# A change to a kernel

A Trainium2 kernel in raw Bass. Each change is traced through the code before it is run; then its result is given, and at the end why.

## The inputs

From the reference program:

~~~python
D_MODEL = 1024
BATCH = 1
SEQ = 1024
DEPTH = 2
DEC_BATCH = 1
DEC_SEQ = 64
PAST_LEN = 1024
CHUNK = 64
D_MIX = D_MODEL
A_WIDTH = D_MIX // 2
A_BLOCKS = 8
A_BLOCK_W = A_WIDTH // A_BLOCKS
CONV_W = 4
LRU_C = 8.0
B_HEAD_DIM = 64
B_WIDTH = D_MIX // 4
B_HEADS = B_WIDTH // B_HEAD_DIM
IDX_HEADS = 8
IDX_DIM = 32
TOPK_MAX = 256
C_HALF = 32
C_HEAD_DIM = 2 * C_HALF
C_WIDTH = D_MIX // 4
C_HEADS = C_WIDTH // C_HEAD_DIM
Q_BLOCK = 128
EPS = 1e-6
IN_SIZES = (A_WIDTH, A_WIDTH, B_WIDTH, B_WIDTH, B_WIDTH, B_WIDTH, IDX_HEADS * IDX_DIM, IDX_DIM, IDX_HEADS,
            C_WIDTH, C_WIDTH, C_WIDTH, C_WIDTH)
D_IN = sum(IN_SIZES)
kernel_name = 'hybrid_rglru_dsa_diffattn_stream_step'
~~~

The reference program's inputs, by name, type and shape:

~~~text
x_prompt: float32 [1, 1024, 1024]
x_sample: float32 [1, 64, 1024]
cache_a_conv: float32 [2, 1, 3, 512]
state_a_h: float32 [2, 1, 512]
cache_b_k: float32 [2, 1, 1024, 4, 64]
cache_b_v: float32 [2, 1, 1024, 4, 64]
cache_b_kidx: float32 [2, 1, 1024, 32]
cache_c_k: float32 [2, 1, 1024, 4, 64]
cache_c_v: float32 [2, 1, 1024, 4, 64]
norm_pre: float32 [2, 1024]
norm_post: float32 [2, 1024]
w_in: float32 [2, 1024, 3368]
w_out: float32 [2, 1024, 1024]
a_conv_w: float32 [2, 4, 512]
a_conv_b: float32 [2, 512]
a_rg_w: float32 [2, 8, 64, 64]
a_rg_b: float32 [2, 512]
a_in_w: float32 [2, 8, 64, 64]
a_in_b: float32 [2, 512]
a_lambda: float32 [2, 512]
c_lam_q1: float32 [2, 32]
c_lam_k1: float32 [2, 32]
c_lam_q2: float32 [2, 32]
c_lam_k2: float32 [2, 32]
c_subln: float32 [2, 64]
~~~

## The kernel

This version passes the check below. Parts that the changes do not touch are left out, as marked.

~~~python
import concourse.bass as bass
from concourse import mybir
from contextlib import ExitStack
DEPTH = 2
P = 128
DM = 1024
KT = DM // P
NPR, NSA = 1024, 64
N = NPR + NSA
NT = 9
SAMPLE = NT - 1
PAST = 1024
AW = 512
AJ = AW // P
TAPS = 4
AXW = (TAPS - 1) + NPR + (TAPS - 1) + NSA
ACW = AXW - (TAPS - 1)
AS0 = NPR + TAPS - 1
HB, DB = 4, 64
HC, DC = 4, 64
CHALF = 32
HI, DI = 8, 32
TOPK = 256
EPS = 1e-6
LRU_C = 8.0
BW = 256
UW = 256
BANK = 512
LOWEST = -3.4028234663852886e38
MASKED = -1e30
UNITS = ["iq", "ik", "ax0", "ax1", "cq", "bq", "ag0", "ag1", "ck", "bk", "bv", "bg", "cg", "cv"]
RING = 2
C_CONVW, C_CONVB, C_RB, C_IB, C_LAM, C_BUF, C_H0 = 0, 16, 20, 24, 28, 32, 44
C_GPRE, C_INIT, C_LAMV, C_SUB = 48, 56, 58, 58 + 4 * CHALF
C_N = C_SUB + DC
def rows(t):
    return P if t < SAMPLE else NSA
def width(t):
    return P * (t + 1) if t < SAMPLE else PAST + NSA
def pieces(w):
    return [(c, min(BANK, w - c)) for c in range(0, w, BANK)]
def even_pieces(w):
    n = -(-w // BANK)
    return [(w // n * i, BANK * i, w // n) for i in range(n)]
TOKENS = [(0, 384), (384, 384), (768, 320)]
FBANKS = 4
GATE = [(0, 364), (364, 364), (728, 363)]
TMG = [(0, 2), (2, 4), (4, 6), (6, 8), (8, 9)]
GATES_AT = [3, 5, 7, 9]
ROOT_AT = 14
SCORED = [t for t in range(NT) if width(t) > TOPK]
SC0, _at = {}, 0
for _t in SCORED:
    SC0[_t] = _at
    _at += width(_t)
SCW = _at
IXW = SCW // 2 + N
ORDER = [7, SAMPLE, 6, 0, 1, 2, 3, 4, 5]
BITS = 31
SPLITS = [6, 2, BITS - 8]
SHARED = 10
ACT_TILES = [6, 7, SAMPLE]
DVE_TILES = [t for t in SCORED if t not in ACT_TILES]
ND = len(DVE_TILES)
NS = len(SCORED)
COUNTS_AT = [3, 4, 4, 5, 6, 6, 7, 8, 8, 9]
FIRST_PROJ = 3
QUOTA = {0: 3, 1: 3, 2: 3, 3: 3, 4: 2, 5: 2, 6: 1}
YTR = 2
LAST_ROWS = [("tm", "cv", 3), ("tm", "cv", 4)]
def units_of(t, kind):
    return 2 if (t, kind) == (SAMPLE, "B") else 4
ATT = [(t, kind, h) for t in ORDER for kind in "CB" for h in range(units_of(t, kind))]
NTH = [ORDER.index(t) for t, _, _ in ATT]
FIRST = [NTH.index(n) for n in range(NT)] + [len(ATT)]
FIRST_B = [FIRST[n] + 4 for n in range(NT)]
def maps_of(i):
    t, kind, _ = ATT[i]
    return 2 if kind == "C" and t != SAMPLE else 1
def last_map(n, kind):
    i = (FIRST_B[n] if kind == "C" else FIRST[n + 1]) - 1
    return ("qk", i, maps_of(i) - 1)
def proj_steps(t):
    return KT if t == SAMPLE else 2 * KT
def schedule():
    units = ATT
    steps = []
    waiting = []
    finish = []
    hold = [FIRST[ORDER.index(SAMPLE) + 1] + FIRST_PROJ]
    def qk(i):
        return [("qk", i, m) for m in range(maps_of(i))]
    def take(i, most):
        new = []
        while waiting and most and i >= hold[0]:
            n, q = waiting.pop(0)
            new.append(("proj", n, q))
            most -= 1
            if q == proj_steps(ORDER[n]) - 1:
                new.append(("square", n))
                finish.append(n)
                hold[0] = i + 2
        return new
    steps += qk(0) + LAST_ROWS
    for i, (t, kind, h) in enumerate(units):
        nk = -(-width(t) // P)
        groups = [("tr", i, g) for g in range(-(-nk // 4))]
        nxt = qk(i + 1) if i + 1 < len(units) else []
        rows_now = [("rows", finish.pop(0))] if finish else []
        quota = QUOTA.get(t, 0)
        pv = [("pv", i - 1)] if i else []
        steps += nxt[:1]
        if len(groups) == 1:
            steps += take(i, 1) + pv + rows_now + nxt[1:] + take(i, quota - 1) + groups
        else:
            steps += rows_now + nxt[1:] + take(i, 1) + groups[:1] + take(i, quota - 1) + pv + groups[1:]
        n = NTH[i]
        if i - FIRST[n] == YTR and n:
            steps.append(("ytr", n - 1))
            waiting += [(n - 1, q) for q in range(proj_steps(ORDER[n - 1]))]
    last = len(units)
    hold[0] = last
    steps.append(("pv", last - 1))
    steps += [("rows", n) for n in finish]
    while waiting:
        hold[0] = last
        new = take(last, 2 * KT)
        steps += new + ([("rows", new[-1][1])] if new[-1][0] == "square" else [])
    steps.append(("ytr", NT - 1))
    waiting += [(NT - 1, q) for q in range(proj_steps(ORDER[-1]))]
    hold[0] = last
    new = take(last, 2 * KT)
    steps += new + [("rows", NT - 1)]
    return steps
def front():
    def mm(u, s, p):
        return [("mm", u, s, p, k) for k in range(KT)]
    steps = [("xt", 0), ("xt", 1), ("xt", 2)] + mm("iq", 0, 0) + [("xt", 3)] + mm("iq", 1, 0)
# ... lines 139 to 142 left out
    def after_piece(done):
        new = []
        if done in GATES_AT:
            j = GATES_AT.index(done)
            new += [("ga", j, g, p) for g in range(2) for p in range(3)]
        if done == ROOT_AT:
            new.append(("root",))
        return new
# ... lines 151 to 180 left out
KPIECES = [(u, s, p) for u in ("ck", "bk") for s in range(2) for p in range(len(TOKENS))]
STAGE = 384
STEPS = schedule()
FRONT = front()
STACKED = [n for n in range(NT) if ORDER[n] != SAMPLE]
PAD_C_AT = [FIRST_B[n] if ORDER[n] != SAMPLE else FIRST[n] + 1 for n in range(NT - 1)] + [None]
MAPS = [s for s in STEPS if s[0] == "qk"]
SLOT = {k: n for n, k in enumerate(MAPS)}
RINGJOB = {k: n for n, k in enumerate([("fm",) + s[1:4] if s[0] == "mm" else s for s in FRONT + LAST_ROWS
                                       if s[0] in ("ga", "tm") or (s[0] == "mm" and s[4] == 0)])}
XJOB = {k: n for n, k in enumerate([s for s in FRONT if s[0] in ("xt", "iw", "iqs", "ix", "ixr")])}
UNIT_END = {u: ("fm", u, 1, 2) for u in UNITS[:10]} | {u: ("tm", u, len(TMG) - 1) for u in UNITS[10:]}
UNIT_END["ik"] = ("fm", "ik", 0, 1)
IKW = N // 4
TJOB = {k: n for n, k in enumerate([s for s in STEPS if s[0] in ("tr", "ytr")])}
def groups_of(i):
    return -(-(-(-width(ATT[i][0]) // P)) // 4)
def build(nc, x0, w_in, acst, gate_w, npost, w_out, ckT, kidxT, vcache,
          y, o_k, o_ik, o_v, o_conv, o_h):
    f32, bf16, i32, u16 = mybir.dt.float32, mybir.dt.bfloat16, mybir.dt.int32, mybir.dt.uint16
    ALU = mybir.AluOpType
    ACT = mybir.ActivationFunctionType
    X = mybir.AxisListType.X
    ctx = ExitStack()
    with ctx:
        f32r = mybir.dt.float32r
        room = [nc.sbuf_base]
        def region(name, cols):
            at = (room[0] + 31) // 32 * 32
            room[0] = at + 4 * cols
            return nc.alloc_sbuf_tensor_at(name, [P, cols], f32, offset=at), at
        def rounded(name, cols, at):
            return nc.alloc_sbuf_tensor_at(name, [P, cols], f32r, offset=at)
        def sb(name, cols, dt=f32):
            at = (room[0] + 31) // 32 * 32
            room[0] = at + cols * (2 if dt == bf16 else 4)
            return nc.alloc_sbuf_tensor_at(name, [P, cols], dt, offset=at)
# ... lines 218 to 243 left out
        qk = r_qk[:, :].rearrange("p (c n) -> p c n", c=8)
# ... lines 245 to 285 left out
        ex = [r_sc[:, b * N:(b + 1) * N] for b in range(4)]
# ... lines 287 to 315 left out
        lamjunk = r_q1[:, 0:CHALF]
        sub2 = sb("sub2", DC)
        ps = ctx.enter_context(nc.psum_tensor("ps", [P, 8 * BANK], f32))
        slot_ap = [ps[:, 0:3 * BANK], ps[:, 3 * BANK:6 * BANK]]
        tbank = ps[:, 6 * BANK:7 * BANK]
        obank = ps[:, 7 * BANK:7 * BANK + 2 * DC]
        mixb = ps[:, 2 * BANK:4 * BANK].rearrange("p (s b) -> p s b", s=2)
        SEMS = []
        def sem(name):
            s = ctx.enter_context(nc.semaphore(name))
            SEMS.append(s)
            return s
        ring_filled = [sem("ring_filled%d" % b) for b in range(FBANKS)]
# ... lines 329 to 334 left out
        o_filled, o_drained = sem("o_filled"), sem("o_drained")
        mix_filled, mix_drained = sem("mix_filled"), sem("mix_drained")
        x_in = [sem("x_in%d" % t) for t in range(NT)]
        cst_in, wg_zero, wg_in = sem("cst_in"), sem("wg_zero"), sem("wg_in")
# ... lines 339 to 362 left out
        negm_ready, comb_ready = sem("negm_ready"), sem("comb_ready")
# ... lines 364 to 369 left out
        setup = ctx.enter_context(nc.semaphore("setup"))
        bits_made = ctx.enter_context(nc.semaphore("bits_made"))
        diag_made = ctx.enter_context(nc.semaphore("diag_made"))
# ... lines 373 to 409 left out
                pool.wait_ge(diag_made, 2)
                for h in range(2):
                    nc.gpsimd.tensor_copy(diag2[0:NSA, NSA * h:NSA * (h + 1)], diagm[0:NSA, 0:NSA])
        def on_slot(key, w=3 * BANK, r=P):
            slot = slot_ap[SLOT[key] % 2][0:r, :]
            if ATT[key[1]][0] != SAMPLE and SLOT[key] % 2:
                slot = slot[:, BANK:]
            return slot[:, 0:min(w, slot.shape[1])]
        def wait_filled(eng, key):
            n = SLOT[key]
            eng.wait_ge(filled[n % 2], n // 2 + 1)
        def wait_drained(eng, key):
            n = SLOT[key]
            eng.wait_ge(drained[n % 2], n // 2 + 1)
        def drains(ins, key):
            return ins.then_inc(drained[SLOT[key] % 2], 1)
        def on_ring(key, w=BANK, r=P):
            b = RINGJOB[key] % FBANKS
            return ps[0:r, BANK * b:BANK * b + w]
        def wait_ring_filled(eng, key):
            n = RINGJOB[key]
            eng.wait_ge(ring_filled[n % FBANKS], n // FBANKS + 1)
        def wait_ring_drained(eng, key):
            n = RINGJOB[key]
            eng.wait_ge(ring_drained[n % FBANKS], n // FBANKS + 1)
        def drains_ring(ins, key):
            return ins.then_inc(ring_drained[RINGJOB[key] % FBANKS], 1)
        def wait_unit(eng, u, s):
            for p in range(len(TOKENS)):
                wait_ring_drained(eng, ("fm", u, s, p))
        def on_x(key, w=2 * BANK, r=P):
            b = FBANKS + 2 * (XJOB[key] % 2)
            return ps[0:r, BANK * b:BANK * b + w]
        def wait_x_filled(eng, key):
            n = XJOB[key]
            eng.wait_ge(x_filled[n % 2], n // 2 + 1)
        def wait_x_drained(eng, key):
            n = XJOB[key]
            eng.wait_ge(x_drained[n % 2], n // 2 + 1)
        def drains_x(ins, key):
            return ins.then_inc(x_drained[XJOB[key] % 2], 1)
        def tokens_ready(eng):
            for key in list(RINGJOB)[-FBANKS:]:
                wait_ring_drained(eng, key)
        def sample_v(kt, kind, h):
            n = 2 * DB if kind == "B" else DB
            col = (0 if kind == "B" else BW) + n * h
            if kt < PAST // P:
                return vc[:, kt, col:col + n], P
            col = {"B": 0, "C": 2}[kind] * BW + n * h
            return vg[0:NSA, SAMPLE, col:col + n], NSA
        def evac_pT(eng, copy, i, g):
            r, w = P, width(ATT[i][0])
            eng.wait_ge(t_filled, TJOB[("tr", i, g)] + 1)
            if i >= 2 and g == 0:
                eng.wait_ge(o_filled, i - 1)
            k0, k1 = 4 * g, min(4 * g + 4, w // P)
            src = tbank.rearrange("p (c n) -> p c n", c=4)
            ins = None
            if k1 > k0:
                ins = copy(pT[i % 2][:, k0:k1, 0:r], src[:, 0:k1 - k0, 0:r])
            if w % P and k1 < 4 * g + 4 and k1 == w // P:
                ins = copy(pT[i % 2][0:w % P, k1, 0:r], src[0:w % P, k1 - k0, 0:r])
            ins.then_inc(t_drained, 1)
        def combine(dve, link, i, f):
            t, kind, h = ATT[i]
            r, w = P, width(t)
            vec = nc.vector
            for m in range(maps_of(i)):
                wait_drained(dve, ("qk", i, m))
            d = [den[0:r, (f + m) % 4:(f + m) % 4 + 1] for m in range(2)]
            rr = [rden[0:r, 2 * (i % 2) + m:2 * (i % 2) + m + 1] for m in range(2)]
            if kind == "B":
                vec.reciprocal(rr[0], d[0]).then_inc(comb_ready, 1)
                return
            if t == SAMPLE:
                link(vec.reciprocal(rr[0], d[0]))
                r1 = rr[0][NSA:P, :]
                vec.tensor_tensor(r1, r1, nlam[NSA:P, :], ALU.mult).then_inc(comb_ready, 1)
                return
            vec.reciprocal(rr[0], d[0])
            link(vec.reciprocal(rr[1], d[1]))
            cf = mixc[0:r, i % 2:i % 2 + 1]
            link(vec.tensor_scalar(cf, d[0], rr[1], nlam[0:r, :], ALU.mult, ALU.mult))
            e0, e1 = ex[2 * (i % 2)][0:r, 0:w], ex[2 * (i % 2) + 1][0:r, 0:w]
            vec.scalar_tensor_tensor(e0, e1, cf, e0, ALU.mult, ALU.add).then_inc(comb_ready, 1)
        def divide(dve, i, link):
            t, kind, h = ATT[i]
            n, r = NTH[i], rows(t)
            vec = nc.vector
            dve.wait_ge(o_filled, i + 1)
            if n >= 2 and kind == "C" and h == 0:
                dve.wait_ge(t_filled, TJOB[("ytr", n - 2)] + 1)
            if kind == "C" and h == 0 and n >= 1:
                dve.wait_ge(y_ready, 2 * n - 1)
            col = (BW if kind == "C" else 0) + DC * h * (4 // units_of(t, kind))
            yy = yt[n % 2][0:r, col:col + DC]
            rr = rden[:, 2 * (i % 2):2 * (i % 2) + 1]
            if t < SAMPLE:
                vec.tensor_scalar(yy, obank[:, 0:DC], rr, None, ALU.mult).then_inc(o_drained, 1)
            elif kind == "C":
                link(vec.tensor_scalar(ysq[NSA:P, :], obank[NSA:P, 0:DC], rr[NSA:P, :], None, ALU.mult))
                link(vec.tensor_copy(ysq[0:NSA, :], ysq[NSA:P, :]))
                vec.scalar_tensor_tensor(yy, obank[0:NSA, 0:DC], rr[0:NSA, :], ysq[0:NSA, :], ALU.mult,
                                         ALU.add).then_inc(o_drained, 1)
            else:
                link(vec.tensor_scalar(ysq[NSA:P, :], obank[NSA:P, DC:2 * DC], rr[NSA:P, :], None, ALU.mult))
                link(vec.tensor_copy(yt[n % 2][0:NSA, col + DC:col + 2 * DC], ysq[NSA:P, :]))
                vec.tensor_scalar(yy, obank[0:NSA, 0:DC], rr[0:NSA, :], None, ALU.mult).then_inc(o_drained, 1)
            dve.wait_ge(o_drained, i + 1)
            if kind == "C":
                vec.scalar_tensor_tensor(ysq[0:r, :], yy, 1.0 / DC, yy, ALU.mult, ALU.mult,
                                         accum_out=msc[0:r, h:h + 1]).then_inc(yh_ready, 1)
        for layer in range(DEPTH):
            x_from = y if layer else x0
            with nc.Block() as block:
                @block.sync
                def _(sp):
                    def load_x(t):
                        r0 = P * t
                        sp.dma_start(xt[t][0:rows(t), :], x_from[r0:r0 + rows(t), :]).then_inc(x_in[t], 16)
                    def load_unit(u):
                        if u >= RING:
                            wait_ring_filled(sp, UNIT_END[UNITS[u - RING]])
                        sp.dma_start(ring[u % RING], w_in[layer, u]).then_inc(w_ready[u % RING], 16)
# ... lines 535 to 566 left out
                    def cross_c(n):
                        r = rows(ORDER[n])
                        for half, ready in zip(qc, (qc_hi, qc_lo)):
                            sp.wait_ge(ready, 4 * STACKED.index(n) + 4)
                            for g in range(2):
                                for m in range(2):
                                    p0, p1 = DB * g + CHALF * m, DB * (1 - g) + CHALF * m
                                    sp.dma_start(half[p1:p1 + CHALF, g, m, :, 0:r].bitcast(f32),
                                                 half[p0:p0 + CHALF, g, m, :, 0:r].bitcast(f32))\
                                      .then_inc(qc_in, 16)
                    def cross_b(n):
                        r = rows(ORDER[n])
                        for half, ready in zip(qb, (qb_hi, qb_lo)):
                            sp.wait_ge(ready, 2 * STACKED.index(n) + 2)
                            for g in range(2):
                                sp.dma_start(half[DB * (1 - g):DB * (2 - g), g, :, 0:r].bitcast(f32),
                                             half[DB * g:DB * (g + 1), g, :, 0:r].bitcast(f32)).then_inc(qb_in, 16)
# ... lines 584 to 603 left out
                    last = max(i for i, (t, _, _) in enumerate(ATT) if t == SAMPLE)
                    def finish(n):
                        t = ORDER[n]
                        r, r0 = rows(t), P * t
                        if n >= 1:
                            sp.wait_ge(res_ready, n)
                        sp.dma_start(xres[0:r, :], x_from[r0:r0 + r, :]).then_inc(xres_in, 16)
                    def store(n):
                        t = ORDER[n]
                        r, r0 = rows(t), P * t
                        sp.wait_ge(res_ready, n + 1)
                        sp.dma_start(y[r0:r0 + r, :], res[0:r, :]).then_inc(y_stored, 16)
# ... lines 616 to 618 left out
                    for s in STEPS:
# ... lines 620 to 625 left out
                        elif s == ("pv", last):
                            sp.wait_ge(o_filled, last + 1)
                            sp.dma_start(wo, w_out[layer]).then_inc(wo_in, 16)
                        elif s[0] == "rows":
# ... lines 630 to 636 left out
                def _(pool):
                    steps = [0]
                    def link(ins):
                        steps[0] += 1
                        ins.then_inc(pool_step, 1)
                        pool.wait_ge(pool_step, steps[0])
# ... lines 643 to 705 left out
                    def pad_c(n):
# ... lines 707 to 723 left out
                        for g in range(4):
                            rg = slice(CHALF * g, CHALF * (g + 1))
                            nc.gpsimd.tensor_copy(qc[0][rg, g // 2, g % 2, :, 0:r],
                                                  qk[rg, QK0["cq"]:QK0["cq"] + 2, cols]).then_inc(qc_hi, 1)
                            pool.wait_ge(qc_hi, 4 * len(before) + g + 1)
                        for g in range(4):
# ... lines 730 to 735 left out
                    def pad_b(n):
# ... lines 737 to 752 left out
                        for g in range(2):
                            rg = slice(DB * g, DB * (g + 1))
                            nc.gpsimd.tensor_copy(qb[0][rg, g, :, 0:r],
                                                  qk[rg, QK0["bq"]:QK0["bq"] + 2, cols]).then_inc(qb_hi, 1)
                            pool.wait_ge(qb_hi, 2 * len(before) + g + 1)
                        for g in range(2):
# ... lines 759 to 765 left out
                    for s in STEPS:
# ... lines 767 to 804 left out
                        elif s[0] == "rows":
                            n = s[1]
                            r = rows(ORDER[n])
                            pool.wait_ge(mix_drained, n + 1)
                            pool.wait_ge(xres_in, 16 * (n + 1))
                            nc.gpsimd.tensor_tensor(res[0:r, :], res[0:r, :], xres[0:r, :], ALU.add)\
                              .then_inc(res_ready, 1)
                @block.scalar
                def _(act):
# ... lines 814 to 821 left out
                    act.wait_ge(lam_s, 2)
                    nc.scalar.activation(lams[:, 2:4], lams[:, 0:2], ACT.Exp).then_inc(lam_e, 1)
                    act.wait_ge(sp_e, 1)
                    nc.scalar.activation(spt[:, 1, :], spt[:, 0, :], ACT.Exp, scale=-1.0).then_inc(sp_e, 1)
                    def evac_fm(u, s, p):
                        key = ("fm", u, s, p)
# ... lines 828 to 878 left out
                    def weights_out():
                        key = ("iw",)
                        wait_x_filled(act, key)
                        nc.scalar.activation(sm[:, 32:32 + SAMPLE * HI], on_x(key, SAMPLE * HI), ACT.Copy)
                        drains_x(nc.scalar.activation(sm[0:NSA, 32 + SAMPLE * HI:32 + NT * HI],
                                                      on_x(key, NT * HI)[0:NSA, SAMPLE * HI:NT * HI], ACT.Copy), key)
                    def stack_out(t, half):
                        key = ("iqs", t, half)
                        r = rows(t)
                        wait_x_filled(act, key)
                        if t in SCORED[2:] and half == 0:
                            wait_x_filled(act, ("ix", SCORED[SCORED.index(t) - 2], HI - 1))
                        src = on_x(key).rearrange("p (g n) -> p g n", g=2)[:, :, 0:2 * r]\
                            .rearrange("p g (c n) -> p g c n", c=2)
                        drains_x(nc.scalar.activation(iqs4[SCORED.index(t) % 2][:, 2 * half:2 * half + 2, :, 0:r], src,
                                                      ACT.Copy), key)
# ... lines 895 to 910 left out
                    def gate_out(j, g, p):
# ... lines 912 to 927 left out
                        act.wait_ge(cvl_done, j + 1)
                        nc.scalar.activation(ax[j][:, 0:ACW], tw[b], ACT.Exp, scale=nsp8[:, j:j + 1]).then_inc(ez_ready, 1)
                        act.wait_ge(ez_ready, j + 1)
                        nc.scalar.activation(tw[b], tw[b], ACT.Tanh, scale=sp4[:, j:j + 1]).then_inc(tanh_ready, 1)
                    def rows_out(u, g):
                        key = ("tm", u, g)
                        t0, t1 = TMG[g]
                        wait_ring_filled(act, key)
                        if u == UNITS[10] and g == 0:
                            act.wait_ge(ya_ready, AJ)
                            act.wait_ge(hl_ready, 1)
                        c = VG0[u] * BW
                        fn = ACT.Silu if u[1] == "g" else ACT.Copy
                        if t0 == SAMPLE:
                            for j in range(2):
                                cj = c + BW // 2 * j
                                ins = nc.scalar.activation(vg[0:NSA, SAMPLE, cj:cj + BW // 2],
                                                           on_ring(key, BW // 2)[NSA * j:NSA * (j + 1), :], fn)
                            drains_ring(ins, key)
                            return
                        src = on_ring(key, (t1 - t0) * BW).rearrange("p (t n) -> p t n", n=BW)
                        drains_ring(nc.scalar.activation(vg[:, t0:t1, c:c + BW], src, fn), key)
                    def count_out(b):
                        act.wait_ge(cand_ready, b + 1)
                        for t in ACT_TILES:
                            c, r = SCORED.index(t), rows(t)
                            nc.scalar.activation(unsel[t][0:r, :], sc[t][0:r, :], ACT.Sign, scale=-1.0,
                                                 bias=cb.bitcast(f32)[0:r, c:c + 1],
                                                 accum_out=cnt[0:r, c:c + 1]).then_inc(act_counted, 1)
# ... lines 957 to 973 left out
                            rows_out(s[1], s[2])
                        elif s[0] == "count":
                            count_out(s[1])
                    act.wait_ge(sel_ready, len(SCORED))
                    nmap = 0
                    for s in STEPS:
                        if s[0] == "qk":
                            i, m = s[1], s[2]
                            r, w = P, width(ATT[i][0])
                            c = nmap % 4
                            act.wait_ge(negm_ready, nmap + 1)
                            if i >= 2:
                                last = TJOB[("tr", i - 2, groups_of(i - 2) - 1)]
                                act.wait_ge(t_filled, last + 1)
                            ins = nc.scalar.activation(ex[2 * (i % 2) + m][0:r, 0:w], on_slot(s, w, r), ACT.Exp,
                                                       bias=negm[0:r, c:c + 1], accum_out=den[0:r, c:c + 1])
                            drains(ins, s)
                            nmap += 1
                        elif s[0] == "tm":
                            rows_out(s[1], s[2])
                        elif s[0] == "tr" and ATT[s[1]][1] == "C":
                            i, g = s[1], s[2]
                            evac_pT(act, nc.scalar.copy, i, g)
                        elif s[0] == "ytr":
                            n = s[1]
                            t = ORDER[n]
                            r = rows(t)
                            act.wait_ge(t_filled, TJOB[s] + 1)
                            src = tbank.rearrange("p (c n) -> p c n", c=4)[:, :, 0:r]
                            dst = yT4[:, t, :, 1, :, 0:r]
                            nc.scalar.activation(dst, src.rearrange("p (a c) n -> p a c n", a=2), ACT.Copy)\
                              .then_inc(t_drained, 1)
                        elif s[0] == "square":
                            n = s[1]
                            r = rows(ORDER[n])
                            act.wait_ge(mix_filled, n + 1)
                            if n >= 1:
                                act.wait_ge(sso_ready, n)
                            if n >= 2:
                                act.wait_ge(rso_ready, n - 1)
                            if ORDER[n] == SAMPLE:
                                act.wait_ge(y_stored, 16 * n)
                                nc.scalar.activation(res2[0:r, 1, :], mixb[NSA:P, 1, :], ACT.Copy).then_inc(half_out, 1)
                                nc.scalar.activation(mixsq2[0:r, 0, :], mixb[0:r, 0, :], ACT.Square,
                                                     accum_out=sso[0:r, n % 2:n % 2 + 1])
                                act.wait_ge(half_out, 1)
                                nc.scalar.activation(mixsq2[0:r, 1, :], res2[0:r, 1, :], ACT.Square,
                                                     accum_out=sso2[0:r, :]).then_inc(sso_ready, 1)
                                continue
                            nc.scalar.activation(mixsq2[0:r, :, :], mixb[0:r, :, :], ACT.Square,
                                                 accum_out=sso[0:r, n % 2:n % 2 + 1]).then_inc(sso_ready, 1)
                @block.vector
                def _(dve):
                    steps = [0]
                    def link(ins):
                        steps[0] += 1
                        ins.then_inc(dve_step, 1)
                        dve.wait_ge(dve_step, steps[0])
# ... lines 1032 to 1041 left out
                    def scale_x(t):
                        r = rows(t)
                        dve.wait_ge(rs_ready, t + 1)
                        vec.tensor_scalar(xt[t][0:r, :], xt[t][0:r, :], rsx[0:r, t:t + 1], None,
                                          ALU.mult).then_inc(xs_ready, 1)
# ... lines 1047 to 1143 left out
                    def count(bound, tiles, op=ALU.is_ge):
                        for t in tiles:
                            c = SCORED.index(t)
                            b = bound if isinstance(bound, float) else bound[0:rows(t), c:c + 1]
                            ins = vec.tensor_scalar(unsel[t][0:rows(t), :], sc[t][0:rows(t), :], b, None,
                                                    op, ALU.add, accum_out=cnt[0:rows(t), c:c + 1])
                        return ins
# ... lines 1151 to 1162 left out
                    link(vec.scalar_tensor_tensor(cb, v, bits[:, 0:1], smask, ALU.bitwise_or, ALU.bitwise_xor))
                    def search(first, rounds):
                        for b in range(first, first + rounds):
                            link(count(cb.bitcast(f32), SCORED))
                            link(vec.tensor_scalar(kb, cnt, float(TOPK), float(2 ** (BITS - 1 - b)),
                                                   ALU.is_lt, ALU.mult))
                            if b + 1 < BITS:
                                link(vec.scalar_tensor_tensor(cb, kb, bits[:, b + 1:b + 2], cb,
                                                              ALU.bitwise_or, ALU.bitwise_xor))
                            else:
                                link(vec.tensor_tensor(cb, cb, kb, ALU.bitwise_xor))
                    def search_shared(first, rounds):
                        for n in range(rounds):
                            b = first + n
# ... lines 1177 to 1255 left out
                    dve.wait_ge(lam_ready, 1)
                    first = {i: MAPS.index(("qk", i, 0)) for i in range(len(ATT))}
                    nmap = 0
                    for s in STEPS:
                        if s[0] == "qk":
                            i, m = s[1], s[2]
                            r, w = P, width(ATT[i][0])
                            c = nmap % 4
                            if m == 0 and i >= 1:
                                combine(dve, link, i - 1, first[i - 1])
                            wait_filled(dve, s)
                            if nmap >= 4:
                                wait_drained(dve, MAPS[nmap - 4])
                            vec.tensor_reduce(negm[0:r, c:c + 1], on_slot(s, w, r), X, ALU.max, negate=True)\
                               .then_inc(negm_ready, 1)
                            nmap += 1
                        elif s[0] == "tr":
                            i, g = s[1], s[2]
                            if g == 0 and i == len(ATT) - 1:
                                combine(dve, link, i, first[i])
                            if ATT[i][1] == "B":
                                evac_pT(dve, vec.tensor_copy, i, g)
                            if g == 0 and i >= 1:
                                divide(dve, i - 1, link)
                        elif s[0] == "pv" and s[1] == len(ATT) - 1:
                            divide(dve, s[1], link)
                        elif s[0] == "rows":
                            n = s[1]
                            r = rows(ORDER[n])
                            dve.wait_ge(rso_ready, n + 1)
                            if n == 0:
                                dve.wait_ge(gpost_in, 16)
                            else:
                                dve.wait_ge(y_stored, 16 * n)
                            if ORDER[n] == SAMPLE:
                                for j, src in enumerate((mixb[0:r, 0, :], res2[0:r, 1, :])):
                                    ins = vec.scalar_tensor_tensor(res2[0:r, j, :], src, rso[0:r, n % 2:n % 2 + 1],
                                                                   gpost2[0:r, j, :], ALU.mult, ALU.mult)
                                ins.then_inc(mix_drained, 1)
                                continue
                            vec.scalar_tensor_tensor(res2[0:r, :, :], mixb[0:r, :, :],
                                                            rso[0:r, n % 2:n % 2 + 1], gpost2[0:r, :, :],
                                                     ALU.mult, ALU.mult).then_inc(mix_drained, 1)
                @block.tensor
                def _(pe):
                    def wait_free(key):
                        n = SLOT[key]
                        if n >= 2:
                            pe.wait_ge(drained[n % 2], n // 2)
                    def fills(ins, key):
                        ins.then_inc(filled[SLOT[key] % 2], 1)
                    def wait_ring_free(key):
                        n = RINGJOB[key]
                        if n >= FBANKS:
                            pe.wait_ge(ring_drained[n % FBANKS], n // FBANKS)
                    def fills_ring(ins, key):
                        ins.then_inc(ring_filled[RINGJOB[key] % FBANKS], 1)
                    def wait_x_free(key):
                        n = XJOB[key]
                        if n >= 2:
                            pe.wait_ge(x_drained[n % 2], n // 2)
                    def fills_x(ins, key):
                        ins.then_inc(x_filled[XJOB[key] % 2], 1)
                    def transpose_x(t):
                        r = rows(t)
                        key = ("xt", t)
                        wait_x_free(key)
                        pe.wait_ge(xs_ready, t + 1)
                        for k in range(KT):
                            ins = nc.tensor.transpose(on_x(key)[:, P * k:P * k + r], xt[t][0:r, P * k:P * (k + 1)],
                                                      ident[0:r, 0:r])
                        fills_x(ins, key)
                    def unit_in(u):
                        n = UNITS.index(u)
                        pe.wait_ge(w_ready[n % RING], 16 * (n // RING + 1))
                        return ring[n % RING]
# ... lines 1332 to 1358 left out
                    def head_weights():
                        key = ("iw",)
                        for p in range(2):
                            wait_ring_drained(pe, ("fm", "ik", 0, p))
                        wait_x_free(key)
                        for t in range(NT):
                            ins = nc.tensor.transpose(on_x(key)[0:rows(t), HI * t:HI * (t + 1)],
                                                      iwT[:, P * t:P * t + rows(t)], ident[0:HI, 0:HI])
                        fills_x(ins, key)
                    def stack(t, half):
                        key = ("iqs", t, half)
                        r = rows(t)
                        wait_x_free(key)
                        for g in (2 * half, 2 * half + 1):
                            rg = slice(DI * g, DI * (g + 1))
                            b0 = BANK * (g % 2)
                            for n, m in enumerate((selh, sell)):
                                ins = nc.tensor.matmul(on_x(key)[:, b0:b0 + 2 * r], m[rg, :],
                                                       iq3[n][rg, :, P * t:P * t + r], start=(n == 0), stop=(n == 1))
                        fills_x(ins, key)
                    def index(t, h):
                        key = ("ix", t, h)
                        if h == 0:
                            wait_x_drained(pe, ("iqs", t, 0))
                            wait_x_drained(pe, ("iqs", t, 1))
                        wait_x_free(key)
                        q = iqs4[SCORED.index(t) % 2][:, h % 4, h // 4, :]
                        keys = iks if t < SAMPLE else ikcs
                        for c0, b0, cn in even_pieces(min(width(t), PAST)):
                            ins = nc.tensor.matmul(on_x(key)[:, b0:b0 + cn], q, keys[:, c0:c0 + cn], start=True, stop=True)
                        fills_x(ins, key)
                    def index_rest():
                        key = ("ixr",)
                        wait_x_free(key)
                        for h in range(HI):
                            q = iqs4[SCORED.index(SAMPLE) % 2][:, h % 4, h // 4, :]
                            ins = nc.tensor.matmul(on_x(key)[:, NSA * h:NSA * (h + 1)], q, iks[:, NPR:N],
                                                   start=True, stop=True)
                        fills_x(ins, key)
                    def gates(j, g, p):
                        key = ("ga", j, g, p)
                        c0, cn = GATE[p]
                        if (j, g, p) == (0, 0, 0):
                            pe.wait_ge(wg_in, 32)
                        if (g, p) == (0, 0):
                            pe.wait_ge(conv_done, j + 1)
                        wait_ring_free(key)
                        fills_ring(nc.tensor.matmul(on_ring(key, cn), wg[:, j, g, :], ac[j][:, c0:c0 + cn],
                                                    start=True, stop=True), key)
# ... lines 1408 to 1455 left out
                    for s in STEPS:
                        if s[0] == "qk":
                            i, m = s[1], s[2]
                            t, kind, h = ATT[i]
                            r, w = P, width(t)
                            if t == SAMPLE and not seen_sample:
                                pe.wait_ge(kc_in, 32)
                                seen_sample = True
                            wait_free(s)
                            n = NTH[i]
                            if h == 0 and m == 0:
                                if t == SAMPLE:
                                    pe.wait_ge(qs_ready, 1 if kind == "C" else 2)
                                elif kind == "C":
                                    pe.wait_ge(qc_in, 16 * 8 * (STACKED.index(n) + 1))
                                else:
                                    pe.wait_ge(qb_in, 16 * 4 * (STACKED.index(n) + 1))
                            g, c = h % 2, h // 2 if units_of(t, kind) == 4 else h
                            cc = (2 if kind == "C" else 0) + c
                            masked = unsel.get(t) if kind == "B" else None
                            if masked is not None:
                                pe.wait_ge(sel_ready, SCORED.index(t) + 1)
                            for c0, cn in pieces(w):
                                out = on_slot(s)[0:r, c0:c0 + cn]
                                diag = t < SAMPLE and c0 + cn == w and masked is None
                                more = diag or masked is not None
                                if t == SAMPLE:
                                    q = (qsc[:, g, c, :, :] if kind == "C" else qsb[:, c, :, :])\
# ... lines 1484 to 1513 left out
                        elif s[0] == "pv":
# ... lines 1515 to 1531 left out
                            ins.then_inc(o_filled, 1)
                        elif s[0] == "ytr":
                            n = s[1]
                            t = ORDER[n]
                            r = rows(t)
                            pe.wait_ge(t_drained, TJOB[s])
# ... lines 1538 to 1540 left out
                                                          yt[n % 2][0:r, P * c:P * (c + 1)], ident[0:r, 0:r])
                            ins.then_inc(t_filled, 1)
                        elif s[0] == "proj":
                            n, part = s[1], s[2]
                            t = ORDER[n]
                            r = rows(t)
                            if part == 0:
                                if n:
                                    pe.wait_ge(mix_drained, n)
                                else:
                                    last = FIRST[ORDER.index(SAMPLE) + 1] - 1
                                    wait_drained(pe, ("qk", last, 0))
                                    wait_drained(pe, ("qk", last - 1, 0))
                                pe.wait_ge(t_drained, TJOB[("ytr", n)] + 1)
                            if n == 0 and part == 0:
                                pe.wait_ge(wo_in, 16)
                                pe.wait_ge(ya_ready, AJ)
                            k = part % KT
                            yk = ag[:, k, P * t:P * t + r] if k < AJ else yTb[k - AJ][t][:, 0:r]
                            if t == SAMPLE:
                                for j in range(2):
                                    ins = nc.tensor.matmul(mixb[NSA * j:NSA * (j + 1), j, :], yk,
                                                           wo[:, k, BANK * j:BANK * (j + 1)],
                                                           start=(k == 0), stop=(k == KT - 1))
                            else:
                                half = part // KT
                                ins = nc.tensor.matmul(mixb[:, half, :], yk, wo[:, k, BANK * half:BANK * (half + 1)],
                                                       start=(k == 0), stop=(k == KT - 1))
                            if part == proj_steps(t) - 1:
# ... lines 1570 to 1573 left out
def kernel(x_prompt, x_sample, cache_a_conv, state_a_h, cache_b_k, cache_b_v, cache_b_kidx, cache_c_k, cache_c_v,
# ... lines 1575 to 1580 left out
    L = DEPTH
# ... lines 1582 to 1589 left out
    def cols(name):
        a, n = col[name]
        return w[..., a:a + n]
    units = []
# ... lines 1594 to 1600 left out
    def channels(a, n):
        return np.asarray(a).reshape(L, n, AJ, P).transpose(0, 3, 1, 2)
# ... lines 1603 to 1614 left out
    def heads_first(a):
        return np.asarray(a).reshape(L, PAST, 2, P).transpose(0, 3, 2, 1)
# ... lines 1617 to 1632 left out
    args = [nc.dram_tensor(n, a.shape, mybir.dt.float32, kind="ExternalInput").ap() for n, a in arrays.items()]
    args += [nc.dram_tensor(n, s, mybir.dt.float32, kind="ExternalOutput").ap() for n, s in outs.items()]
# ... lines 1635 to 1643 left out
    def group(g):
        s = slice(0, NPR) if g == 0 else slice(NPR, N)
        return [c(o_conv[g]), c(o_h[g]), c(o_k[0][:, None, s]), c(o_v[0][:, None, s]), c(o_ik[:, None, s]),
                c(o_k[1][:, None, s]), c(o_v[1][:, None, s])]
    return tuple([c(y[None, 0:NPR]), c(y[None, NPR:N])] + group(0) + group(1))
~~~

## The check

Each version is built for the chip and then run in the instruction-level simulator with its race detector on. The run must end, and the outputs must be finite and agree with the reference within bounds. A version can fail by a data race, a semaphore race, a deadlock, NaN or inf, wrong values, a read of memory that it has not written, or a refusal by the build. The simulator fills memory that was never written with NaN and refuses most reads of bytes that still belong to an earlier tile.

## Change 1, to the kernel above

~~~diff
--- before.py
+++ after.py
@@ -67,6 +67,8 @@
 FIRST_PROJ = 3
 QUOTA = {0: 3, 1: 3, 2: 3, 3: 3, 4: 2, 5: 2, 6: 1}
 YTR = 2
+NARROW_MIX = (1, 3)
+NARROW_END = 7
 LAST_ROWS = [("tm", "cv", 3), ("tm", "cv", 4)]
 def units_of(t, kind):
     return 2 if (t, kind) == (SAMPLE, "B") else 4
@@ -82,51 +84,80 @@
     return ("qk", i, maps_of(i) - 1)
 def proj_steps(t):
     return KT if t == SAMPLE else 2 * KT
+def mix_place(n):
+    return 1 if n in NARROW_MIX else 2 if n == NT - 2 else 0
+def same_place(n):
+    return [m for m in range(n) if mix_place(m) == mix_place(n)]
 def schedule():
     units = ATT
     steps = []
     waiting = []
     finish = []
     hold = [FIRST[ORDER.index(SAMPLE) + 1] + FIRST_PROJ]
-    def qk(i):
-        return [("qk", i, m) for m in range(maps_of(i))]
+    begun = [0]
+    def scores(i):
+        new = []
+        if begun[0] <= i < len(units):
+            begun[0] = i + 1
+            if i:
+                new.append(("comb", i - 1))
+            for m in range(maps_of(i)):
+                new += [("qk", i, m), ("exp", i, m)]
+        return new
     def take(i, most):
         new = []
         while waiting and most and i >= hold[0]:
-            n, q = waiting.pop(0)
+            n, q = waiting[0]
+            if n >= NT - 2 and i < len(units):
+                break
+            waiting.pop(0)
             new.append(("proj", n, q))
             most -= 1
             if q == proj_steps(ORDER[n]) - 1:
                 new.append(("square", n))
-                finish.append(n)
-                hold[0] = i + 2
+                late = 1 if width(units[min(i, len(units) - 1)][0]) > BANK else 2
+                finish.append((i + late, n))
+                if mix_place(n + 1) == mix_place(n):
+                    hold[0] = i + late + 1
         return new
-    steps += qk(0) + LAST_ROWS
+    steps += scores(0) + LAST_ROWS
     for i, (t, kind, h) in enumerate(units):
         nk = -(-width(t) // P)
         groups = [("tr", i, g) for g in range(-(-nk // 4))]
-        nxt = qk(i + 1) if i + 1 < len(units) else []
-        rows_now = [("rows", finish.pop(0))] if finish else []
+        rows_now = [("rows", finish.pop(0)[1])] if finish and finish[0][0] <= i else []
         quota = QUOTA.get(t, 0)
-        pv = [("pv", i - 1)] if i else []
-        steps += nxt[:1]
+        pv = [("pv", i - 1), ("div", i - 1)] if i else []
+        n = NTH[i]
+        ytr = []
+        if i - FIRST[n] == YTR and n:
+            ytr = [("ytr", n - 1)]
+        nxt = scores(i + 1)
+        if not nxt:
+            nxt = [("comb", i)]
         if len(groups) == 1:
-            steps += take(i, 1) + pv + rows_now + nxt[1:] + take(i, quota - 1) + groups
+            steps += nxt[:3] + take(i, 1) + pv + rows_now + nxt[3:] + ytr + take(i, quota - 1) + groups
+        elif t == SAMPLE or (True and kind == "B"):
+            steps += nxt
+            steps += rows_now + ytr + take(i, 1) + groups[:1]
+            ahead = []
+            if i + 2 < len(units) and maps_of(i + 1) == maps_of(i + 2) == 1:
+                ahead = [("qk", i + 2, 0), ("exp", i + 2, 0)]
+                begun[0] = i + 3
+            steps += ahead[:1] + take(i, quota - 1) + (groups[1:2] + pv if ahead else pv + groups[1:2])
+            steps += groups[2:] + ahead[1:]
         else:
-            steps += rows_now + nxt[1:] + take(i, 1) + groups[:1] + take(i, quota - 1) + pv + groups[1:]
-        n = NTH[i]
-        if i - FIRST[n] == YTR and n:
-            steps.append(("ytr", n - 1))
+            steps += rows_now + nxt + ytr + take(i, 1) + groups[:1] + take(i, quota - 1) + pv + groups[1:]
+        if ytr:
             waiting += [(n - 1, q) for q in range(proj_steps(ORDER[n - 1]))]
     last = len(units)
     hold[0] = last
-    steps.append(("pv", last - 1))
-    steps += [("rows", n) for n in finish]
+    steps += [("pv", last - 1), ("div", last - 1)]
+    steps += [("rows", n) for _, n in finish]
     while waiting:
         hold[0] = last
         new = take(last, 2 * KT)
-        steps += new + ([("rows", new[-1][1])] if new[-1][0] == "square" else [])
-    steps.append(("ytr", NT - 1))
+        steps += new + ([("rows", new[-1][1])] if new[-1][0] == "square" and new[-1][1] < NT - 2 else [])
+    steps += [("ytr", NT - 1), ("rows", NT - 2)]
     waiting += [(NT - 1, q) for q in range(proj_steps(ORDER[-1]))]
     hold[0] = last
     new = take(last, 2 * KT)
@@ -319,7 +350,8 @@
         slot_ap = [ps[:, 0:3 * BANK], ps[:, 3 * BANK:6 * BANK]]
         tbank = ps[:, 6 * BANK:7 * BANK]
         obank = ps[:, 7 * BANK:7 * BANK + 2 * DC]
-        mixb = ps[:, 2 * BANK:4 * BANK].rearrange("p (s b) -> p s b", s=2)
+        banks = ps[:, :].rearrange("p (s b) -> p s b", b=BANK)
+        mixbs = [banks[:, 2:4, :], banks[:, 4:6, :], banks[:, 0:2, :]]
         SEMS = []
         def sem(name):
             s = ctx.enter_context(nc.semaphore(name))
@@ -413,7 +445,7 @@
         def on_slot(key, w=3 * BANK, r=P):
             slot = slot_ap[SLOT[key] % 2][0:r, :]
             if ATT[key[1]][0] != SAMPLE and SLOT[key] % 2:
-                slot = slot[:, BANK:]
+                slot = slot[:, BANK:] if width(ATT[key[1]][0]) > BANK else ps[0:r, BANK:2 * BANK]
             return slot[:, 0:min(w, slot.shape[1])]
         def wait_filled(eng, key):
             n = SLOT[key]
@@ -977,7 +1009,7 @@
                     act.wait_ge(sel_ready, len(SCORED))
                     nmap = 0
                     for s in STEPS:
-                        if s[0] == "qk":
+                        if s[0] == "exp":
                             i, m = s[1], s[2]
                             r, w = P, width(ATT[i][0])
                             c = nmap % 4
@@ -985,9 +1017,9 @@
                             if i >= 2:
                                 last = TJOB[("tr", i - 2, groups_of(i - 2) - 1)]
                                 act.wait_ge(t_filled, last + 1)
-                            ins = nc.scalar.activation(ex[2 * (i % 2) + m][0:r, 0:w], on_slot(s, w, r), ACT.Exp,
+                            ins = nc.scalar.activation(ex[2 * (i % 2) + m][0:r, 0:w], on_slot(("qk", i, m), w, r), ACT.Exp,
                                                        bias=negm[0:r, c:c + 1], accum_out=den[0:r, c:c + 1])
-                            drains(ins, s)
+                            drains(ins, ("qk", i, m))
                             nmap += 1
                         elif s[0] == "tm":
                             rows_out(s[1], s[2])
@@ -1007,6 +1039,7 @@
                             n = s[1]
                             r = rows(ORDER[n])
                             act.wait_ge(mix_filled, n + 1)
+                            mixb = mixbs[mix_place(n)]
                             if n >= 1:
                                 act.wait_ge(sso_ready, n)
                             if n >= 2:
@@ -1261,8 +1294,6 @@
                             i, m = s[1], s[2]
                             r, w = P, width(ATT[i][0])
                             c = nmap % 4
-                            if m == 0 and i >= 1:
-                                combine(dve, link, i - 1, first[i - 1])
                             wait_filled(dve, s)
                             if nmap >= 4:
                                 wait_drained(dve, MAPS[nmap - 4])
@@ -1270,18 +1301,16 @@
                                .then_inc(negm_ready, 1)
                             nmap += 1
                         elif s[0] == "tr":
-                            i, g = s[1], s[2]
-                            if g == 0 and i == len(ATT) - 1:
-                                combine(dve, link, i, first[i])
-                            if ATT[i][1] == "B":
-                                evac_pT(dve, vec.tensor_copy, i, g)
-                            if g == 0 and i >= 1:
-                                divide(dve, i - 1, link)
-                        elif s[0] == "pv" and s[1] == len(ATT) - 1:
+                            if ATT[s[1]][1] == "B":
+                                evac_pT(dve, vec.tensor_copy, s[1], s[2])
+                        elif s[0] == "comb":
+                            combine(dve, link, s[1], first[s[1]])
+                        elif s[0] == "div":
                             divide(dve, s[1], link)
                         elif s[0] == "rows":
                             n = s[1]
                             r = rows(ORDER[n])
+                            mixb = mixbs[mix_place(n)]
                             dve.wait_ge(rso_ready, n + 1)
                             if n == 0:
                                 dve.wait_ge(gpost_in, 16)
@@ -1463,6 +1492,9 @@
                                 seen_sample = True
                             wait_free(s)
                             n = NTH[i]
+                            if h == 0 and m == 0 and n == NARROW_END:
+                                pe.wait_ge(mix_drained, NARROW_MIX[-1] + 1)
+                                wait_drained(pe, MAPS[SLOT[s] - 1])
                             if h == 0 and m == 0:
                                 if t == SAMPLE:
                                     pe.wait_ge(qs_ready, 1 if kind == "C" else 2)
@@ -1544,13 +1576,17 @@
                             n, part = s[1], s[2]
                             t = ORDER[n]
                             r = rows(t)
+                            mixb = mixbs[mix_place(n)]
                             if part == 0:
-                                if n:
-                                    pe.wait_ge(mix_drained, n)
-                                else:
-                                    last = FIRST[ORDER.index(SAMPLE) + 1] - 1
-                                    wait_drained(pe, ("qk", last, 0))
-                                    wait_drained(pe, ("qk", last - 1, 0))
+                                if same_place(n):
+                                    pe.wait_ge(mix_drained, same_place(n)[-1] + 1)
+                                if mix_place(n) == 2:
+                                    wait_drained(pe, MAPS[-1])
+                                    wait_drained(pe, MAPS[-2])
+                                if not same_place(n):
+                                    wide = FIRST[ORDER.index(SAMPLE) + (1 if n == 0 else 2)] - 1
+                                    wait_drained(pe, ("qk", wide, 0))
+                                    wait_drained(pe, ("qk", wide - 1, 0))
                                 pe.wait_ge(t_drained, TJOB[("ytr", n)] + 1)
                             if n == 0 and part == 0:
                                 pe.wait_ge(wo_in, 16)
~~~

### Trace

1. Hunks in order.
- Constants: `NARROW_MIX`, `NARROW_END`.
- `mix_place`, `same_place`, and a new `schedule()`: separate `exp`, `comb`, `div` steps, `qk` issued two units ahead in B and sample units, `ytr` and `rows` moved.
- `mixbs`: banks 2-3, 4-5, 0-1.
- `on_slot`: a narrow odd slot becomes bank 1.
- ACT: exponentials hang on `exp`; `square` picks a mix place.
- DVE: `combine` on `comb`, `divide` on `div`, `rows` picks a place.
- PE: extra waits at unit n = 7; new waits at part 0 of `proj`.

2. Numbers. `ORDER` has widths 1024, 1088, 896, 128, 256, 384, 512, 640, 768. `FIRST` = 0, 8, 14, 22, 30, 38, 46, 54, 62, 70. Maps per n are 12, 6, 12, then 12 each, so unit 22 starts at slot 30 and unit 54 at slot 78, both even. Places: n = 1, 3 use banks 4-5; n = 7 uses 0-1; the rest use 2-3.

3. Does the map order survive the look-ahead? At i=4, `scores(5)`, then ahead `qk` 6 with `begun` = 7. At i=5, `scores(6)` is empty, so `nxt = [("comb", 5)]`, ahead 7. This continues to i=11 (ahead 13). At i=12 `maps_of(14)` is 2, so no ahead; at i=13 `scores(14)` gives comb 13 and unit 14. At i=68 there is no i+2; i=68 and i=69 give comb 68 and comb 69. Every unit has one comb, and exps follow the qk order, so `nmap` on ACT and DVE agree.

4. Slices in the one-group branch: for C, `nxt[:3]` is comb, qk 0, exp 0 and `nxt[3:]` is qk 1, exp 1. For B the first three are everything. Nothing is lost.

5. Can look-ahead overwrite `den`, `rden` or `ex`? Exp i+2 uses a `den` column one beyond unit i+1, and comb(i+1) precedes the reduce of unit i+3 on DVE. `rden` parity: comb(i) runs in step i, div(i-1) reads the other parity, and div(i-2) sits in step i-1. `ex`: exp(i+2) waits `t_filled` for the last `tr` group of unit i, and stands after `groups[2:]`.

6. Does the look-ahead form a cycle? Sample step i, PE: tr g0, qk(i+2), tr g1, pv(i-1), tr g2. qk(i+2) needs exp(i) to have drained its slot, which was in step i-2. For B units with look-ahead, DVE runs evac g0, reduce(i+2), evac g1, div(i-1), in PE's order. For C, ACT runs the three evacuations and then exp(i+2). `evac_pT` g0 waits `o_filled` i-1, met by pv(i-2) one step earlier. No cycle.

7. Wide to narrow: bank 1 was half of an even wide slot. Slot 31 (unit 22, m=1) is the first in bank 1. Slot 28 was the last even wide one, and slot 30 on the same PE queue waits for its drain. Slot 29 lies in banks 4-5.

8. Narrow to wide: slot 78 takes banks 0-1. `wait_free` covers slot 76 and `wait_drained(pe, MAPS[SLOT[s] - 1])` covers slot 77 in bank 1. Slot 79 takes banks 4-5, which n = 3 used; `pe.wait_ge(mix_drained, NARROW_MIX[-1] + 1)` waits for 4.

9. Projections by hand. n=0 starts at i=17: one each for 17-21, then 3, 3, 3, 2, ending at 25; rows(0) due at 27. n=1 takes part 0 at 25, three at 26, three at 27, the last at 28. Its square waits `y_stored` 16, and rows(0) stands in step 27, before it. rows(1) comes at 30. n=2 runs 28-33 and waits `mix_drained` 1; rows(2) at 35. n=3 runs 33-38, waits 2; rows(3) at 40. So the wait for 4 at unit 54 is reachable.

10. n=4 runs 41-46 and sets hold to 49; n=5 runs 49-54, rows(5) at 55; n=6 runs 57-64, rows(6) at 65. n=7 is held until i=70. Then come ytr(8), rows(7), and n=8, which waits `mix_drained` 7, met by rows(6). Each wait's producer is an earlier step.

11. First use of each mix place. n=0: units 12 and 13 drained, the last sample units over banks 2 and 3. n=1: `FIRST[3] - 1` = 21, so units 21 and 20 drain; slots 28 and 29 are the last wide ones before the narrow stretch. n=7: `MAPS[-1]` and `MAPS[-2]` drained. Each place then has its own `mix_drained` count, and `rows` steps stay in order 0, 1, 2, ..., so the counts mean those tiles.

12. A new overlap: square(n+1) may run before rows(n). Does it overwrite `sso` or `rso`? They alternate by `n % 2`. `sso` is guarded by `act.wait_ge(rso_ready, n - 1)`. An `rso` write for n needs rows(n-2) done: proj 2 waits 1, proj 3 waits 2, proj 4 waits 3, proj 5 waits 5, proj 6 waits 6, which also covers proj 7 on the same queue, and proj 8 waits 7. `res2[0:r, 1, :]` in the sample square waits for store 0. `mixsq2` is declared in left-out lines; the old code already let a square run beside the previous Pool add and store, so `res` could not share it safely.

13. Bank conflicts: in steps 25-53 scores use banks 0 and 1, and mixes 2-3 and 4-5. The Trainium skill makes two engines in one bank and quadrant an error, reads included. Reduce and exp of one map are ordered by `negm_ready`; square and rows of one mix by `sso_ready`, then `rso_ready`. Place 1 is touched by no score between slots 29 and 79.

14. `tbank` with `ytr` moved: `TJOB` is rebuilt from `STEPS`, and PE waits `t_drained` for each index, so fills and evacuations alternate. `ytr` n-1 stands at FIRST[n]+2, while the last division of n-1 stands at FIRST[n]. `divide` for unit FIRST[n] waits `y_ready` 2n-1, concerning the previous tile's C half, long finished.

15. Operands: the new views are plain PSUM slices of one bank per matmul, read only by ACT and DVE. Each engine function assigns `mixb` before its printed uses. Pool and SP hooks within `STEPS` (left-out lines, `pad_c`, `pad_b`) cannot be traced fully; `qk`, `tr`, `pv`, `ytr`, `rows` and `square` names survive, and the printed waits show no backward dependence.

16. Weighing: no fault found in the printed lines. The riskiest new access is the n=1 and n=3 projections in banks 4-5 beside running scores; it is closed by the drains of units 20 and 21 at entry and `mix_drained` 4 at exit. Remaining risk lies in unseen Pool and SP hooks tied to the earlier `qk`. A pass is the forecast.

Verdict before the run: it passes the check (chance of passing: 80 in 100).

### Result

The version passed the check. It also gave the right result on a Trainium2 chip.

## Why change 1 passed

A near version failed with a data race:

~~~text
PsumBankConflict: PSUM bank conflict (core 0): PE WRITE(ps) and the earlier DVE READ(ps) both use PSUM bank 1, partitions 0-31, and nothing orders them: the earlier instruction is DVE instruction #895 and engine PE is only synchronized with DVE instructions through #894.
Prior Instruction I-3883 : DVE TensorReduce wait:S[drained_b]>=37 out=[dt.float32@sm_68_set+153:[[256, 128], [1, 1]]] in=[dt.float32@ps_set+512:[[4096, 128], [1, 512]]] op=AluOpType.max axis=AxisListType.X negate=True  update:S[negm_ready]++1
[cut]
~~~

From that version to this one:

~~~diff
--- before.py
+++ after.py
@@ -1495,4 +1495,5 @@
                             if h == 0 and m == 0 and n == NARROW_END:
                                 pe.wait_ge(mix_drained, NARROW_MIX[-1] + 1)
+                                wait_drained(pe, MAPS[SLOT[s] - 1])
                             if h == 0 and m == 0:
                                 if t == SAMPLE:
~~~

The weak point is the return from narrow to wide scores. The new `on_slot` puts every odd map of width at most `BANK` in `ps[0:r, BANK:2 * BANK]`, bank 1, which a wide even map also covers. Unit 54 opens n = 7 with slot 78, width 640, banks 0 and 1. `wait_free` asks for `drained[0]` >= 39, which covers even slots up to 76 and says nothing of slot 77, the last narrow odd map.

`wait_drained(pe, MAPS[SLOT[s] - 1])` closes this: slot 77 needs `drained[1]` >= 39. That increment comes from ACT's exponential, which first waits on `negm_ready` from the DVE reduce of the same map, so both readers are finished.

The near version differs only by this line. Its message names a `TensorReduce` of 512 columns at `ps_set+512` waiting `drained_b` >= 37. That is slot 77, since `MAPS[nmap - 4]` is slot 73 and 73 // 2 + 1 = 37. PE was synchronized only through the DVE instruction before it. The rule is the skill's: two engines may not be in one PSUM bank and quadrant together, reads included; the message enforces it.

Narrowing at slot 30 needs no extra wait: it already waits for slot 28, the last wide even map.

The trace in hindsight. Step 8 decided it: slot 76 by `wait_free`, slot 77 by the added wait, `mix_drained` 4 for slot 79.

Step 13 is false in "in steps 25-53 scores use banks 0 and 1": `scores(i + 1)` issues unit 54 in step 53, so slot 79 in banks 4-5 falls there; step 8's waits guard it. Step 6 is false in "which was in step i-2" for the first two units of each look-ahead stretch (i = 4, 5, 18, 19, 58, 59, 66, 67): exp(4) comes from `scores(4)` in step 3 and exp(5) from `scores(5)` in step 4, so in step i-1, still earlier than qk(i+2).

The projection counts of steps 9 and 10 recount correctly. Step 12 on `mixsq2`, and step 15 on the Pool and SP hooks, rested on left-out lines; the pass settles both for the checker, and the chip gave the right result.

To carry over. When a change makes an alternating PSUM slot share a bank with its neighbour for some widths, check at each width change that the writer waits for the last user of every bank it covers, not only for the previous user of its own slot parity.
